# A change to a kernel

A Trainium2 kernel in Tile for eight cores. Each change is traced through the code before it is run; then its result is given, and at the end why.

## The inputs

From the reference program:

~~~python
D_MODEL = 1024
BATCH = 1
SEQ = 256
DEPTH = 2
CTX_LEN = 256
GRID_W = 64
HEAD_DIM = 64
ROPE_BASE = 10000.0
BLOCK = 128
A_HEADS = 8
A_KV = 2
WINDOW = 128
B_HEADS = 8
B_KV = 2
LRU_WIDTH = D_MODEL
LRU_BLOCKS = 16
LRU_BLOCK_DIM = LRU_WIDTH // LRU_BLOCKS
CONV_W = 4
LRU_C = 8.0
D_FF = 4 * D_MODEL
N_BRANCH = 3
ALPHA = (2 * DEPTH) ** 0.25
BETA = (8 * DEPTH) ** -0.25
LN_EPS = 1e-5
RMS_EPS = 1e-6
NEG_INF = -1e30
IN_COLS = (A_HEADS + 2 * A_KV + B_HEADS + 2 * B_KV) * HEAD_DIM + 2 * LRU_WIDTH + N_BRANCH * D_MODEL
kernel_name = "hybrid_parallel_gated_dit_block"
_drawn_inputs = setup_float32
def setup_float32(seed: int = 0) -> dict:
    key = jax.random.key(0)
    ks = jax.random.split(key, 32)
    f32 = jnp.float32
    L = DEPTH
    bd = LRU_BLOCK_DIM
    def nrm(k, shape, scale):
        return jax.random.normal(k, shape, f32) * scale
    u = jax.random.uniform(ks[17], (L, 2, LRU_WIDTH), f32, 0.9, 0.999)
    p = u ** (1.0 / LRU_C)
    c_lam = jnp.log(p) - jnp.log1p(-p)
    return {
        "x": nrm(ks[0], (BATCH, SEQ, D_MODEL), 1.0),
        "c": nrm(ks[1], (BATCH, D_MODEL), 1.0),
        "ctx": nrm(ks[2], (BATCH, CTX_LEN, D_MODEL), 1.0),
        "c_ctx": nrm(ks[3], (D_MODEL,), 1.0),
        "w_ada": nrm(ks[4], (L, D_MODEL, 6 * D_MODEL), D_MODEL ** -0.5),
        "b_ada": nrm(ks[5], (L, 6 * D_MODEL), 0.02),
        "w_in": nrm(ks[6], (L, D_MODEL, IN_COLS), D_MODEL ** -0.5),
        "a_sink": nrm(ks[7], (L, A_HEADS), 0.5),
        "b_q_gain": 1.0 + nrm(ks[8], (L, HEAD_DIM), 0.02),
        "b_k_gain": 1.0 + nrm(ks[9], (L, HEAD_DIM), 0.02),
        "c_conv_w": nrm(ks[10], (L, CONV_W, LRU_WIDTH), CONV_W ** -0.5),
        "c_conv_b": nrm(ks[11], (L, LRU_WIDTH), 0.02),
        "c_wr": nrm(ks[12], (L, 2, LRU_BLOCKS, bd, bd), bd ** -0.5),
        "c_br": nrm(ks[13], (L, 2, LRU_WIDTH), 0.02),
        "c_wi": nrm(ks[14], (L, 2, LRU_BLOCKS, bd, bd), bd ** -0.5),
        "c_bi": nrm(ks[15], (L, 2, LRU_WIDTH), 0.02),
        "c_lam": c_lam,
        "w_br_a": nrm(ks[18], (L, A_HEADS * HEAD_DIM, D_MODEL), BETA * (A_HEADS * HEAD_DIM) ** -0.5),
        "w_br_b": nrm(ks[19], (L, B_HEADS * HEAD_DIM, D_MODEL), BETA * (B_HEADS * HEAD_DIM) ** -0.5),
        "w_br_c": nrm(ks[20], (L, LRU_WIDTH, D_MODEL), BETA * LRU_WIDTH ** -0.5),
        "w_out": nrm(ks[21], (L, D_MODEL, D_MODEL), BETA * D_MODEL ** -0.5),
        "ln1_g": 1.0 + nrm(ks[22], (L, D_MODEL), 0.02),
        "ln1_b": nrm(ks[23], (L, D_MODEL), 0.02),
        "w_ff1": nrm(ks[24], (L, D_MODEL, D_FF), D_MODEL ** -0.5),
        "w_ff2": nrm(ks[25], (L, D_FF, D_MODEL), BETA * D_FF ** -0.5),
        "ln2_g": 1.0 + nrm(ks[26], (L, D_MODEL), 0.02),
        "ln2_b": nrm(ks[27], (L, D_MODEL), 0.02),
    }
def setup_float32(seed=0):
    import zlib
    import numpy as np
    out = dict(_drawn_inputs(seed))
    spreads = {}
    factors = {'a_sink': 179.496,
     'b_q_gain': 30.032,
     'b_k_gain': 29.766,
     'c_conv_b': 3.864,
     'c_br': 51.4,
     'c_bi': 25.645}
    for name, (base, spread) in spreads.items():
        noise = np.random.default_rng([zlib.crc32(name.encode()), seed]).standard_normal(out[name].shape)
        drawn = base * np.exp(spread * noise) if base else spread * noise
        out[name] = __import__('jax').numpy.asarray(drawn.astype(out[name].dtype))
    for name, factor in factors.items():
        out[name] = (out[name] * factor).astype(out[name].dtype)
    return out
def setup_inputs():
    return {k: jnp.asarray(v).astype(jnp.bfloat16) for k, v in setup_float32(0).items()}
~~~

## The kernel

This version passes the check below.

~~~python
import numpy as np
import ml_dtypes
import concourse.bass as bass
from concourse import mybir
BF = mybir.dt.bfloat16
F32 = mybir.dt.float32
ALU = mybir.AluOpType
AF = mybir.ActivationFunctionType
AX = mybir.AxisListType
ALPHA = 4.0 ** 0.25
LN_EPS = 1e-5
RMS_EPS = 1e-6
GROUPS = [list(range(8))]
def input_shard_spec():
    A = ("core_a", "core_b", "hbm")
    return {
        "c_conv_w": (None, None, A), "c_conv_b": (None, A),
        "c_br": (None, None, A), "c_bi": (None, None, A), "c_lam": (None, None, A),
        "c_wr": (None, None, A, None, None), "c_wi": (None, None, A, None, None),
        "w_br_a": (None, None, A), "w_br_b": (None, None, A), "w_br_c": (None, None, A),
        "w_out": (None, None, A), "w_ff1": (None, None, A), "w_ff2": (None, A, None),
        "ln1_g": (None, A), "ln1_b": (None, A), "ln2_g": (None, A), "ln2_b": (None, A),
        "a_sink": (None, A),
    }
def _consts():
    p = np.arange(128)
    d = p % 64
    inv = 10000.0 ** (-np.arange(16, dtype=np.float32) / 16)
    t = np.arange(256)
    pos = np.where((d < 32)[:, None], (t // 64)[None, :], (t % 64)[None, :]).astype(np.float32)
    ang = pos * inv[d % 16][:, None].astype(np.float32)
    perm = np.zeros((128, 128), np.float32)
    for m in range(128):
        if m % 32 < 16:
            perm[m + 16, m] = -1.0
        else:
            perm[m - 16, m] = 1.0
    ones = np.ones((128, 128), np.float32)
    ones[64:128, 0:64] = 0.0
    c32 = np.concatenate([np.cos(ang), np.sin(ang), perm, ones], 1).astype(np.float32)
    q = np.arange(128)[:, None]
    j = np.arange(128)[None, :]
    m0 = np.where(j > q, -1e30, 0.0)
    m1 = np.where(j < q, -1e30, 0.0)
    sel = np.zeros((128, 8))
    sel[:, [0, 2, 5, 7]] = 1
    s32 = np.zeros((128, 256))
    s32[0:32:2, 0:128] = -1.0 / 1024
    s32[1:32:2, 128:256] = -1.0 / 1024
    one = np.ones((128, 128))
    c16 = np.concatenate([np.eye(128), m0, m1, sel, one, s32], 1).astype(ml_dtypes.bfloat16)
    return c32, c16
def kernel(tc, ins, outs):
    nc = tc.nc
    V, S, G, T = nc.vector, nc.scalar, nc.gpsimd, nc.tensor
    out = outs[0]
    from contextlib import ExitStack
    es = ExitStack()
    with es:
        wp = es.enter_context(tc.sbuf_pool(name="wp", bufs=1))
        kp = es.enter_context(tc.sbuf_pool(name="kp", bufs=2))
        ps = es.enter_context(tc.psum_pool(name="ps", bufs=6))
        pt = es.enter_context(tc.psum_pool(name="pt", bufs=2))
        def W(shape, dt, name):
            return wp.tile(shape, dt, name=name)
        NOSYNC = mybir.DependencyInfo(mybir.DependencyClass.NoSync, mybir.DependencyReason.DATA)
        cur = {"load": None, "prev": [], "now": []}
        GELU, LNEXP = "gelu_apprx_tanh_and_others", "natural_log_exp_and_others"
        def phase(name):
            ld = S.preload_act_table_set(name)
            for i in cur["now"]:
                tc.add_manual_dep(ld.ins, i.ins.name, NOSYNC)
            if cur["load"] is not None:
                tc.add_manual_dep(ld.ins, cur["load"].ins.name, NOSYNC)
            cur["load"], cur["now"] = ld, []
        def act(*a, **kw):
            i = S.activation(*a, **kw)
            if cur["load"] is not None:
                tc.add_manual_dep(i.ins, cur["load"].ins.name, NOSYNC)
            cur["now"].append(i)
            return i
        rb = {}
        for nm in ("yab", "yc", "m", "r1"):
            for s in range(2):
                rb[nm, 0, s] = W([128, 8, 256], BF, f"rb_{nm}{s}")
            rb[nm, 1, 1] = rb[nm, 0, 0]
        for s in range(2):
            rb["ff", 0, s] = rb["yab", 0, s]
            rb["r2", 0, s] = rb["yc", 0, s]
        rb["yc", 1, 1] = rb["yab", 0, 1]
        rb["ff", 1, 1] = rb["m", 0, 1]
        rb["out", 1, 1] = rb["r1", 0, 1]
        for nm in ("s1", "s2"):
            for s in range(2):
                rb[nm, 0, s] = W([32, 256], BF, f"rb_{nm}{s}")
            rb[nm, 1, 1] = rb[nm, 0, 0]
        md1 = W([128, 8, 4], F32, "md1")
        md2 = {i: W([128, 8, 4], BF, f"md2{i}") for i in (0, 2)}
        shared = []
        for t in list(rb.values()) + [md1, md2[0], md2[2]]:
            if not any(t is u for u in shared):
                shared.append(t)
        cc = es.enter_context(tc.collective(replica_groups=GROUPS, shared_outs=[t[:] for t in shared], sems=32))
        semi = [0]
        def send(dst, src, pat, how="repeat"):
            sem = cc.sems[semi[0]]
            semi[0] += 1
            inc = cc.remote_dma_broadcast_einops(dst[:], src, remote_sem=sem, **{how: pat})
            trig = cc.last_trigger
            cc.wait_inc(sem, inc, acquire=[dst[:]])
            return trig
        SYNC = mybir.DependencyInfo(mybir.DependencyClass.Sync, mybir.DependencyReason.DATA)
        def after(trig, *loads):
            for ld in loads:
                tc.add_manual_dep(ld.ins, trig.ins.name, SYNC)
        AGP = "R p f -> S p R f"
        dma = nc.sync.dma_start
        adma = nc.scalar.dma_start
        pid = nc.sync.partition_id()
        kv = pid // 4
        own = bass.ds(pid * 128, 128)
        c32n, c16n = _consts()
        c32d = nc.inline_tensor(c32n, name="c32d")
        c16d = nc.inline_tensor(c16n, name="c16d")
        c16 = W([128, c16n.shape[1]], BF, "c16")
        c32 = W([128, c32n.shape[1]], F32, "c32")
        ident = c16[:, 0:128]
        masks = [c16[:, 128:256], c16[:, 256:384]]
        sel = [c16[:, 384:388], c16[:, 388:392]]
        ones16 = c16[:, 392:520]
        cosT, sinT, perm, ones = c32[:, 0:256], c32[:, 256:512], c32[:, 512:640], c32[:, 640:768]
        selmu, sele2 = c16[0:32, 520:648], c16[0:32, 648:776]
        onesb = ones[64:128, :]
        vr = W([64, 128], BF, "vr")
        crow = W([32, 128], BF, "crow")
        V.memset(vr[:], 1.0)
        V.memset(crow[:], 0.0)
        adma(out=crow[0:8, :], in_=ins["c_ctx"].rearrange("(k c) -> k c", c=128))
        adma(out=crow[8:16, :], in_=ins["c"].rearrange("o (k c) -> (o k) c", c=128))
        adma(out=c16[:], in_=c16d[:, :])
        wada = {}
        def alloc_ada(l):
            wada[l, False] = wp.tile([128, 8, 2, 128], BF, name="wadaA")
            wada[l, True] = wp.tile([128, 8, 4, 128], BF, name="wadaB")
        def load_ada(l, js):
            t = wada[l, js[0] > 1]
            v = ins["w_ada"][l].rearrange("(k p) (j c) -> p k j c", p=128, j=6)
            return [dma(out=t[:, :, j - 2 if j > 1 else j, :], in_=v[:, :, j, own]) for j in js]
        alloc_ada(0)
        load_ada(0, (1, 0))
        dma(out=crow[16:28, :], in_=ins["b_ada"].rearrange("l (j c) -> (l j) c", c=1024)[:, own])
        xn = wp.tile([128, 4, 1024], BF, name="xnw1")
        dma(out=xn[:, 0:2, :], in_=ins["ctx"][0].rearrange("(t p) c -> p t c", p=128))
        dma(out=xn[:, 2:4, :], in_=ins["x"][0].rearrange("(t p) c -> p t c", p=128))
        dma(out=vr[0:8, :], in_=ins["c_conv_w"].rearrange("l k c -> (l k) c"))
        dma(out=vr[8:10, :], in_=ins["c_conv_b"][:, :])
        dma(out=vr[10:14, :], in_=ins["c_br"].rearrange("l k c -> (l k) c"))
        dma(out=vr[14:18, :], in_=ins["c_bi"].rearrange("l k c -> (l k) c"))
        dma(out=vr[18:22, :], in_=ins["c_lam"].rearrange("l k c -> (l k) c"))
        win, wbrab, wbrc, wout, w1, w2 = [{} for _ in range(6)]
        def win_src(l):
            w = ins["w_in"][l]
            return (w[:, 1536:6656].rearrange("(k p) (t c) -> p k t c", p=128, t=5),
                    w[:, 0:1536].rearrange("(k p) (t c) -> p k t c", p=128, t=2))
        def load_wide(l, b):
            return dma(out=win[l][:, :, 384 + 128 * b:512 + 128 * b], in_=win_src(l)[0][:, :, b, own])
        def load_head(l, i):
            off = pid * 64 if i == 0 else kv * 64 + (512, 640)[i - 1]
            return [dma(out=win[l][:, :, 128 * i + 64 * b:128 * i + 64 * b + 64], in_=win_src(l)[1][:, :, b, bass.ds(off, 64)])
                    for b in range(2)]
        def load_br(l):
            wbrab[l] = W([128, 8, 128], BF, "wbrab")
            a = dma(out=wbrab[l][0:64], in_=ins["w_br_a"][l].rearrange("(h p) c -> p h c", p=64))
            b = dma(out=wbrab[l][64:128], in_=ins["w_br_b"][l].rearrange("(h p) c -> p h c", p=64))
            wbrc[l] = W([128, 8, 128], BF, "wbrc")
            c = dma(out=wbrc[l][:], in_=ins["w_br_c"][l].rearrange("(k p) c -> p k c", p=128))
            wout[l] = W([128, 8, 128], BF, "wout")
            d = dma(out=wout[l][:], in_=ins["w_out"][l].rearrange("(k p) c -> p k c", p=128))
            return [a, b, c, d]
        def load_w1(l):
            w1[l] = W([128, 8, 512], BF, "xnw1" if l else "w10")
            v = ins["w_ff1"][l].rearrange("(k p) c -> p k c", p=128)
            return [dma(out=w1[l][:, 4 * h:4 * h + 4], in_=v[:, 4 * h:4 * h + 4]) for h in range(2)]
        def load_w2(l):
            w2[l] = W([128, 4, 1024], BF, "hTw2" if l else "w20")
            v = ins["w_ff2"][l].rearrange("(k p) c -> p k c", p=128)
            return [dma(out=w2[l][:, 2 * h:2 * h + 2], in_=v[:, 2 * h:2 * h + 2]) for h in range(2)]
        bd = W([128, 4, 2, 128], BF, "bd")
        G.memset(bd[:], 0.0)
        vec = {i: W([128, 8, 4, 32], BF, f"vec{i}") for i in (0, 2)}
        vrow = W([128, 4, 2, 65], BF, "vrow")
        nmx = [W([128, 2, 128], BF, f"nmx{s}") for s in range(2)]
        xp = W([128, 2, 260], BF, "xp")
        for t in (nmx[0], nmx[1], xp, vec[0], vec[2]):
            G.memset(t[:], 0.0)
        G.memset(vrow[:], 1.0)
        win[0] = W([128, 8, 1024], BF, "win0")
        load_wide(0, 0)
        load_wide(0, 1)
        for i, n in enumerate(("ln1_g", "ln1_b", "ln2_g", "ln2_b")):
            dma(out=vr[22 + 2 * i:24 + 2 * i, :], in_=ins[n][:, :])
        dma(out=vr[58:60, 64:128], in_=ins["b_q_gain"][:, :])
        dma(out=vr[60:62, 64:128], in_=ins["b_k_gain"][:, :])
        snk = W([1, 2], BF, "snk")
        dma(out=snk[:], in_=ins["a_sink"].rearrange("l h -> h l"))
        def mmt():
            return ps.tile([128, 512], F32, name="mm")
        def tpt(shape, dt):
            return pt.tile(shape, dt, name="tp")
        phase(GELU)
        cps_ = tpt([128, 32], BF)
        T.transpose(cps_[:], crow[:], ident[0:32, 0:32])
        ct = W([128, 32], F32, "ct")
        V.tensor_copy(ct[:], cps_[:])
        cth = W([128, 16], F32, "cth")
        act(cth[:], ct[:, 0:16], AF.Tanh, scale=0.5)
        csl = W([128, 16], F32, "csl")
        V.scalar_tensor_tensor(out=csl[:], in0=cth[:], scalar=1.0, in1=ct[:, 0:16], op0=ALU.add, op1=ALU.mult)
        V.tensor_scalar(out=csl[:], in0=csl[:], scalar1=0.5, scalar2=None, op0=ALU.mult)
        chl = W([128, 8, 2, 2], BF, "chl")
        cv = csl[:].rearrange("p (v k) -> p k v", v=2)
        V.tensor_copy(chl[:, :, 0, :], cv)
        V.tensor_tensor(out=chl[:, :, 1, :], in0=cv, in1=chl[:, :, 0, :], op=ALU.subtract)
        mod = [W([128, 6, 2], F32, f"mod{l}") for l in range(2)]
        def ada(l, js):
            p = tpt([128, 24], F32)
            pv = p[:].rearrange("p (j h v) -> p j h v", j=6, h=2)
            for j in js:
                for k in range(8):
                    T.matmul(p[:, 4 * j:4 * j + 4], lhsT=wada[l, j > 1][:, k, j - 2 if j > 1 else j, :],
                             rhs=chl[:, k].rearrange("p h v -> p (h v)"), start=(k == 0), stop=(k == 7))
            j0, j1 = min(js), max(js) + 1
            mo = mod[l][:, j0:j1, :]
            V.tensor_tensor(out=mo, in0=pv[:, j0:j1, 0, :], in1=ct[:, 16 + 6 * l + j0:16 + 6 * l + j1].rearrange(
                "p (j o) -> p j o", o=1).broadcast_to([128, j1 - j0, 2]), op=ALU.add)
            V.tensor_tensor(out=mo, in0=mo, in1=pv[:, j0:j1, 1, :], op=ALU.add)
        ada(0, (1, 0))
        m1 = W([128, 4], F32, "m1")
        V.tensor_copy(m1[:, 0:2], mod[0][:, 0, :])
        V.tensor_scalar(out=m1[:, 2:4], in0=mod[0][:, 1, :], scalar1=1.0, scalar2=None, op0=ALU.add)
        t_md1 = send(md1, m1[:], AGP)
        ld = []
        for g, n in enumerate(("c_wr", "c_wi")):
            for b in range(2):
                ld.append(dma(out=bd[64 * b:64 * b + 64, :, g, 64 * b:64 * b + 64],
                              in_=ins[n][:, :, b].rearrange("l d i j -> i (l d) j")))
        ld += load_head(0, 0) + load_head(0, 1)
        ld.append(dma(out=c32[:], in_=c32d[:, :]))
        ld += load_head(0, 2)
        ld += load_ada(0, (3, 4, 2, 5))
        ld += [load_wide(0, b) for b in range(2, 5)]
        ld += load_w1(0)
        ld += load_br(0)
        xo = kp.tile([128, 4, 128], BF, name="xo", bufs=1)
        ld.append(dma(out=xo[:, 0:2, :], in_=ins["ctx"][0].rearrange("(t p) c -> p t c", p=128)[:, :, own]))
        ld.append(dma(out=xo[:, 2:4, :], in_=ins["x"][0].rearrange("(t p) c -> p t c", p=128)[:, :, own]))
        after(t_md1, *ld)
        hT = W([128, 8, 512], BF, "hTw2")
        for k in range(8):
            tp = tpt([128, 512], BF)
            for t in range(4):
                T.transpose(tp[:, 128 * t:128 * t + 128], xn[:, t, 128 * k:128 * k + 128], ident)
            if k % 2:
                V.tensor_copy(hT[:, k, :], tp[:])
            else:
                S.copy(hT[:, k, :], tp[:])
        for k in range(8):
            o = hT[:, k, 0:256]
            V.tensor_scalar(out=o, in0=o, scalar1=md1[:, k, 2:3], scalar2=md1[:, k, 0:1], op0=ALU.mult, op1=ALU.add)
            o = hT[:, k, 256:512]
            if k in (0, 2, 3, 5, 6):
                S.activation(o, o, AF.Identity, bias=md1[:, k, 1:2], scale=md1[:, k, 3:4])
            else:
                V.tensor_scalar(out=o, in0=o, scalar1=md1[:, k, 3:4], scalar2=md1[:, k, 1:2], op0=ALU.mult, op1=ALU.add)
        vps = tpt([128, 64], BF)
        T.transpose(vps[:], vr[:], ident[0:64, 0:64])
        vt = W([128, 64], F32, "vt")
        V.tensor_copy(vt[:], vps[:])
        hb = W([128, 8], F32, "hb")
        V.tensor_scalar(out=hb[:], in0=vt[:, 10:18], scalar1=0.5, scalar2=None, op0=ALU.mult)
        dg = W([128, 8, 128], BF, "dg")
        for i in range(8):
            G.tensor_scalar(out=dg[:, i, :], in0=ident, scalar1=vt[:, i:i + 1], scalar2=None, op0=ALU.mult)
        agb = W([128, 8], F32, "agb")
        V.tensor_scalar(out=agb[:], in0=vt[:, 22:30], scalar1=ALPHA, scalar2=None, op0=ALU.mult)
        hlm = W([4, 1], F32, "hlm")
        V.tensor_tensor(out=hlm[:], in0=c16[0:4, 2:3], in1=c16[0:4, 3:4], op=ALU.add)
        lnc = W([128, 2], F32, "lnc")
        V.memset(lnc[:, 0:1], float(np.log(0.5)))
        V.memset(lnc[:, 1:2], float(1.0 + 2.0 ** -23))
        rmsb = W([128, 1], F32, "rmsb")
        V.memset(rmsb[0:64, :], 1.0)
        V.memset(rmsb[64:128, :], RMS_EPS)
        sp = W([128, 4], F32, "sp")
        spt = W([128, 4], F32, "spt")
        lam = vt[:, 18:22]
        kcol = W([128, 4], F32, "kcol")
        sk = W([128, 2], F32, "sk")
        n8sk = W([128, 2], F32, "n8sk")
        snf = W([1, 2], F32, "snf")
        ax0 = kp.tile([128, 512], F32, name="ax", bufs=2)
        def late_vectors():
            S.activation(sp[:], lam, AF.Abs)
            act(sp[:], sp[:], AF.Exp, scale=-1.0)
            act(sp[:], sp[:], AF.Ln, bias=1.0)
            V.tensor_scalar(out=spt[:], in0=lam, scalar1=-1.0, scalar2=0.0, op0=ALU.mult, op1=ALU.max)
            V.tensor_tensor(out=sp[:], in0=sp[:], in1=spt[:], op=ALU.add)
            V.tensor_scalar(out=kcol[:], in0=sp[:], scalar1=-4.0, scalar2=None, op0=ALU.mult)
            V.tensor_copy(snf[:], snk[:])
            skp = tpt([128, 2], F32)
            T.matmul(skp[:], lhsT=ones[0:1, :], rhs=snf[:], start=True, stop=True)
            V.tensor_copy(sk[:], skp[:])
            V.tensor_scalar(out=n8sk[:], in0=sk[:], scalar1=-8.0, scalar2=None, op0=ALU.mult)
        def own_residual():
            tp = tpt([128, 512], BF)
            for t in range(4):
                T.transpose(tp[:, 128 * t:128 * t + 128], xo[:, t, :], ident)
            S.activation(ax0[:], tp[:], AF.Identity, scale=ALPHA)
        gs, bs = W([128, 3, 2], F32, "gs"), W([128, 3, 2], F32, "bs")
        g1h = W([128, 2, 2], F32, "g1h")
        gtmp = W([128, 3, 2], F32, "gtmp")
        def ln_set(i):
            ml, jsh, gcol = ((0, 3, 22), (1, 0, 26), (1, 3, 23))[i]
            G.tensor_scalar(out=gtmp[:, i, :], in0=mod[ml][:, jsh + 1, :], scalar1=1.0, scalar2=None, op0=ALU.add)
            G.tensor_scalar(out=gs[:, i, :], in0=gtmp[:, i, :], scalar1=vt[:, gcol:gcol + 1], scalar2=None, op0=ALU.mult)
            V.scalar_tensor_tensor(out=bs[:, i, :], in0=gtmp[:, i, :], scalar=vt[:, gcol + 2:gcol + 3],
                                   in1=mod[ml][:, jsh, :], op0=ALU.mult, op1=ALU.add)
            if i == 1:
                return None
            m2 = W([128, 4], BF, f"m2{i}")
            G.tensor_scalar(out=m2[:, 0:2], in0=gs[:, i, :], scalar1=-1.0, scalar2=None, op0=ALU.mult)
            G.tensor_copy(m2[:, 2:4], bs[:, i, :])
            t = send(md2[i], m2[:], AGP)
            for v in range(2):
                for h in range(2):
                    V.tensor_copy(vec[i][:, :, 2 * v + h, 0:1], md2[i][:, :, 2 * h + v:2 * h + v + 1])
            return t
        gsbs = {}
        def mk_gsbs(i, wt):
            t = gsbs[i] = W([128, 512], BF, f"gsbs{i}")
            p = mmt()
            for k in range(8):
                T.matmul(p[:], lhsT=vec[i][:, k].rearrange("p a b -> p (a b)"), rhs=wt[:, k, :], start=(k == 0), stop=(k == 7))
            S.copy(t[:], p[:])
        def ln_send(l, nm, s, r, gi):
            tr_ = None
            r16 = kp.tile([128, 256], BF, name="h", bufs=8)
            V.tensor_copy(r16[:], r)
            rq = kp.tile([128, 256], BF, name="h", bufs=8)
            S.activation(rq[:], r, AF.Square)
            sp_ = tpt([4, 256], F32)
            T.matmul(sp_[:], lhsT=sel[0], rhs=r16[:], start=True, stop=False)
            T.matmul(sp_[:], lhsT=sel[1], rhs=rq[:], start=False, stop=True)
            st = kp.tile([4, 2, 256], BF, name="st", bufs=2)
            V.tensor_copy(st[:, 0, :], sp_[:])
            V.scalar_tensor_tensor(out=st[:, 1, :], in0=st[:, 0, :], scalar=hlm[:, 0:1], in1=sp_[:], op0=ALU.mult, op1=ALU.subtract)
            ts_ = send(rb["s" + nm, l, s], st[:, 1, :], "R p f -> S (R p) f")
            if gi is not None:
                rt = kp.tile([128, 256], BF, name="h", bufs=8)
                V.tensor_scalar(out=rt[:], in0=r, scalar1=gs[:, gi, s:s + 1], scalar2=None, op0=ALU.mult)
                tr_ = send(rb["r" + nm, l, s], rt[:], AGP)
            return tr_, ts_
        def ln_recv(l, nm, s, corr_wanted):
            st = rb["s" + nm, l, s]
            p = mmt()
            T.matmul(p[:, 0:256], lhsT=selmu, rhs=st[:], start=True, stop=True)
            T.matmul(p[:, 256:512], lhsT=sele2, rhs=st[:], start=True, stop=True)
            mu, e2 = p[:, 0:256], p[:, 256:512]
            b = 64 * s
            corr = None
            var = kp.tile([128, 256], F32, name="var")
            S.activation(var[:], mu, AF.Square)
            if corr_wanted:
                corr = kp.tile([128, 256], BF, name="corr")
                S.copy(corr[b:b + 32, :], mu[b:b + 32, :])
            V.scalar_tensor_tensor(out=var[:], in0=var[:], scalar=-1.0, in1=e2, op0=ALU.mult, op1=ALU.add)
            V.tensor_scalar(out=var[:], in0=var[:], scalar1=0.0, scalar2=LN_EPS, op0=ALU.max, op1=ALU.add)
            act(var[:], var[:], AF.Ln)
            if corr_wanted:
                act(corr[b + 32:b + 64, :], var[b + 32:b + 64, :], AF.Exp, scale=0.5)
            rstd = kp.tile([128, 256], F32, name="rstd")
            act(rstd[:], var[:], AF.Exp, scale=-0.5)
            return dict(mu=mu, rstd=rstd, corr=corr)
        def ln_norm(r, st):
            t = kp.tile([128, 256], F32, name="f1", bufs=6)
            V.tensor_tensor(out=t[:], in0=r, in1=st["mu"], op=ALU.subtract)
            V.tensor_tensor(out=t[:], in0=t[:], in1=st["rstd"][:], op=ALU.mult)
            return t
        def affine(dst, t, g, b):
            V.tensor_scalar(out=dst, in0=t[:], scalar1=g, scalar2=b, op0=ALU.mult, op1=ALU.add)
        pend = []
        def layer(l, src, ax):
            streams = (1,) if l else (0, 1)
            lo0 = 256 if l else 0
            def proj(c0, ss):
                if l == 0:
                    p = mmt()
                    for k in range(8):
                        T.matmul(p[:], lhsT=win[l][:, k, c0:c0 + 128], rhs=hT[:, k, :], start=(k == 0), stop=(k == 7))
                    return [(p[:], 0, 512)]
                res = []
                for s in ss:
                    p = mmt()
                    for k in range(8):
                        T.matmul(p[:, 0:256], lhsT=win[l][:, k, c0:c0 + 128], rhs=src(k, s), start=(k == 0), stop=(k == 7))
                    res.append((p[:, 0:256], 256 * s, 256 * s + 256))
                return res
            zq = kp.tile([128, 512], F32, name="zq", bufs=1)
            zk = kp.tile([128, 512], F32, name="zk", bufs=1)
            def do_xr(ss):
                for p, lo, hi in proj(384, ss):
                    for s in range(lo // 256, hi // 256):
                        V.tensor_copy(xp[:, s, 1:257], p[:, 256 * s - lo:256 * s - lo + 256])
            def do_z(z, c0, ss, gcol):
                pieces = proj(c0, ss)
                for p, lo, hi in pieces:
                    V.tensor_scalar(out=z[:, lo:hi], in0=p, scalar1=gcol, scalar2=None, op0=ALU.mult)
                return pieces
            def do_v(ss):
                for s in ss:
                    for t in (2 * s, 2 * s + 1):
                        p = tpt([128, 128], F32)
                        for k in range(8):
                            lh = src(k, s)[:, 128 * (t % 2):128 * (t % 2) + 128]
                            T.matmul(p[:], lhsT=lh, rhs=win[l][:, k, 256:384], start=(k == 0), stop=(k == 7))
                        V.tensor_copy(vrow[:, t, :, 0:64], p[:].rearrange("p (h d) -> p h d", h=2))
            if l:
                phase(GELU)
                do_xr((0,))
                do_xr((1,))
            else:
                do_xr((0, 1))
            gl = kp.tile([128, 512], F32, name="gl", bufs=1)
            yrp = proj(512, (1,))
            cps = mmt()
            for s in range(2):
                for j in range(4):
                    T.matmul(cps[:, 256 * s:256 * s + 256], lhsT=dg[:, 4 * l + j, :], rhs=xp[:, s, j:j + 256],
                             start=(j == 0), stop=(j == 3))
            xc = kp.tile([128, 512], BF, name="xc", bufs=1)
            V.tensor_scalar(out=xc[:], in0=cps[:], scalar1=vt[:, 8 + l:9 + l], scalar2=None, op0=ALU.add)
            for p, lo, hi in yrp:
                act(gl[:, lo:hi], p, AF.Gelu_apprx_tanh)
            tr, ti = [], []
            for d in range(2):
                for g, lst in ((0, tr), (1, ti)):
                    p = mmt()
                    T.matmul(p[:], lhsT=bd[:, 2 * l + d, g, :], rhs=xc[:], start=True, stop=True)
                    t = kp.tile([128, 512], F32, name=f"t{g}{d}", bufs=1)
                    act(t[:], p[:], AF.Tanh, bias=hb[:, 4 * g + 2 * l + d:4 * g + 2 * l + d + 1], scale=0.5)
                    lst.append(t)
            def rms(pieces, c0):
                sq = kp.tile([128, 512], F32, name="f2", bufs=3)
                for p, lo, hi in pieces:
                    S.activation(sq[64:128, lo:hi], p[64:128, :], AF.Square)
                p = mmt()
                T.matmul(p[:, c0:512], lhsT=onesb, rhs=sq[64:128, c0:512], start=True, stop=True)
                rs = kp.tile([128, 512], F32, name="f2", bufs=3)
                act(rs[:, c0:512], p[:, c0:512], AF.Ln, bias=rmsb[:], scale=1.0 / 64)
                act(rs[:, c0:512], rs[:, c0:512], AF.Exp, scale=-0.5)
                return rs
            def rope(z):
                p2 = mmt()
                T.matmul(p2[:, 0:256], lhsT=perm, rhs=z[:, 256:512], start=True, stop=True)
                t1 = kp.tile([128, 256], F32, name="f1", bufs=6)
                V.tensor_tensor(out=t1[:], in0=p2[:, 0:256], in1=sinT, op=ALU.mult)
                G.tensor_tensor(out=z[:, 256:512], in0=z[:, 256:512], in1=cosT, op=ALU.mult)
                V.tensor_tensor(out=z[:, 256:512], in0=t1[:], in1=z[:, 256:512], op=ALU.add)
            def scaled(z, rs, c0, name):
                o = kp.tile([128, 512], BF, name=name, bufs=1)
                V.tensor_tensor(out=o[:, c0:512], in0=z[:, c0:512], in1=rs[:, c0:512], op=ALU.mult)
                return o
            gt = kp.tile([128, 3, 512], BF, name="gt", bufs=1)
            def gate(j):
                for p, lo, hi in proj(640 + 128 * j, (1,)):
                    S.copy(gt[:, j, lo:hi], p)
            qg, kg = vt[:, 58 + l:59 + l], vt[:, 60 + l:61 + l]
            phase(LNEXP)
            if l == 0:
                rq_ = rms(do_z(zq, 0, (0, 1), qg), 0)
                rope(zq)
                rk_ = rms(do_z(zk, 128, (0, 1), kg), 0)
                rope(zk)
                do_v((0, 1))
                late_vectors()
            else:
                rk_ = rms(do_z(zk, 128, (0, 1), kg), 0)
                rope(zk)
                rq_ = rms(do_z(zq, 0, (1,), qg), 256)
                rope(zq)
                do_v((0,))
                do_v((1,))
            qT = scaled(zq, rq_, lo0, "qT")
            kT = scaled(zk, rk_, 0, "kT")
            if l == 0:
                ada(0, (3, 4, 2, 5))
                G.tensor_scalar(out=g1h[:, 0, :], in0=mod[0][:, 2, :], scalar1=0.5, scalar2=None, op0=ALU.mult)
                t_md2 = ln_set(0)
                alloc_ada(1)
                load_ada(1, (1, 0))
                load_ada(1, (2, 3, 4, 5))
            gate(0)
            if l:
                gate(1)
                gate(2)
                mk_gsbs(2, w1[1])
            HS = (slice(0, 64), slice(64, 128))
            def att_max(s):
                nk = 256 * (s + 1)
                q0 = 256 * s
                mx = kp.tile([128, 2, 2], F32, name="mx", bufs=4)
                for qt in range(2):
                    for h in range(2):
                        p = mmt()
                        msk = h == 0 and s == 1
                        T.matmul(p[:, 0:nk], lhsT=qT[HS[h], q0 + 128 * qt:q0 + 128 * qt + 128], rhs=kT[HS[h], 0:nk],
                                 start=True, stop=not msk)
                        if msk:
                            c = 256 + 128 * (1 - qt)
                            T.matmul(p[:, c:c + 128], lhsT=ident, rhs=masks[qt], start=False, stop=True)
                        V.reduce_max(out=mx[:, h, qt:qt + 1], in_=p[:, 0:nk], axis=AX.X)
                nm = nmx[s]
                V.tensor_scalar(out=nm[:, :, 0:1], in0=mx[:, 0, :].rearrange("p (a b) -> p a b", b=1), scalar1=-1.0,
                                scalar2=n8sk[:, l:l + 1], op0=ALU.mult, op1=ALU.min)
                V.tensor_scalar(out=nm[:, :, 64:65], in0=mx[:, 1, :].rearrange("p (a b) -> p a b", b=1), scalar1=-1.0,
                                scalar2=None, op0=ALU.mult)
                tp = tpt([128, 256], BF)
                for qt in range(2):
                    T.transpose(tp[:, 128 * qt:128 * qt + 128], nm[:, qt, :], ident)
                nmT = kp.tile([128, 256], BF, name="h", bufs=8)
                V.tensor_copy(nmT[:], tp[:])
                es = kp.tile([128, 2], F32, name="es", bufs=4)
                act(es[:], nm[:, :, 0:1].rearrange("p a b -> p (a b)"), AF.Exp, bias=sk[:, l:l + 1], scale=0.125)
                return nmT, es
            def att_prob(s, nmT):
                q = slice(256 * s, 256 * s + 256)
                pT = [kp.tile([128, 2 * (s + 1), 256], BF, name=f"pT{s}{h}", bufs=1) for h in range(2)]
                for c2 in range(s + 1):
                    for h in range(2):
                        p = mmt()
                        for e in range(2):
                            c = 2 * c2 + e
                            o = p[:, 256 * e:256 * e + 256]
                            msk = h == 0 and c2 == 1
                            T.matmul(o, lhsT=kT[HS[h], 128 * c:128 * c + 128], rhs=qT[HS[h], q], start=True, stop=False)
                            T.matmul(o, lhsT=ones16[HS[h], :], rhs=nmT[HS[h], :], start=False, stop=not msk)
                            if msk:
                                qt = 1 - e
                                T.matmul(o[:, 128 * qt:128 * qt + 128], lhsT=ident, rhs=masks[1 - qt], start=False, stop=True)
                        act(pT[h][:, 2 * c2:2 * c2 + 2, :].rearrange("p a b -> p (a b)"), p[:], AF.Exp, scale=0.125)
                return pT
            def att_out(s, pT, es):
                nch = 2 * (s + 1)
                yps = ps.tile([128, 2, 2, 65], F32, name="mm")
                for h in range(2):
                    for qt in range(2):
                        for c in range(nch):
                            T.matmul(yps[:, qt, h, :], lhsT=pT[h][:, c, 128 * qt:128 * qt + 128], rhs=vrow[:, c, h, :],
                                     start=(c == 0), stop=(c == nch - 1))
                dn = kp.tile([128, 2, 2], F32, name="dn", bufs=4)
                V.tensor_tensor(out=dn[:, :, 0:1], in0=yps[:, :, 0, 64:65], in1=es[:].rearrange("p (a b) -> p a b", b=1), op=ALU.add)
                V.tensor_copy(dn[:, :, 1:2], yps[:, :, 1, 64:65])
                V.reciprocal(dn[:], dn[:])
                y = kp.tile([128, 2, 2, 64], BF, name="h", bufs=8)
                V.tensor_tensor(out=y[:], in0=yps[:, :, :, 0:64], in1=dn[:].rearrange("p a (b o) -> p a b o", o=1).broadcast_to([128, 2, 2, 64]), op=ALU.mult)
                tp = tpt([128, 256], BF)
                for qt in range(2):
                    T.transpose(tp[:, 128 * qt:128 * qt + 128], y[:, qt].rearrange("p h d -> p (h d)"), ident)
                yT = kp.tile([128, 256], BF, name="h", bufs=8)
                S.copy(yT[:], tp[:])
                return send(rb["yab", l, s], yT[:], AGP)
            mxs = {s: att_max(s) for s in streams}
            trig = {}
            if l == 0:
                gate(1)
                trig["yab", 0] = att_out(0, att_prob(0, mxs[0][0]), mxs[0][1])
                gate(2)
                mk_gsbs(0, w1[0])
            pl = att_prob(1, mxs[1][0])
            hsum = []
            for d in range(2):
                a, u = tr[d], ti[d]
                kc = kcol[:, 2 * l + d:2 * l + d + 1]
                act(a[:], a[:], AF.Exp, bias=kc, scale=kc)
                if l == 0:
                    G.tensor_tensor(out=u[:], in0=u[:], in1=xc[:], op=ALU.mult)
                    G.tensor_tensor(out=u[:], in0=u[:], in1=xc[:], op=ALU.add)
                else:
                    V.scalar_tensor_tensor(out=u[:], in0=u[:], scalar=1.0, in1=xc[:], op0=ALU.add, op1=ALU.mult)
                q = kp.tile([128, 512], F32, name="f2", bufs=3)
                S.activation(q[:], a[:], AF.Square)
                act(q[:], q[:], AF.Ln, bias=lnc[:, 1:2], scale=-1.0)
                act(q[:], q[:], AF.Exp, scale=0.5, bias=lnc[:, 0:1])
                V.tensor_tensor(out=u[:], in0=u[:], in1=q[:], op=ALU.mult)
                h = kp.tile([128, 512], F32, name=("zq", "zk")[d], bufs=1)
                if d == 0:
                    V.tensor_tensor_scan(out=h[:], data0=a[:], data1=u[:], initial=0.0, op0=ALU.mult, op1=ALU.add)
                else:
                    V.tensor_tensor_scan(out=h[:, 0:256][:, ::-1], data0=a[:, 0:256][:, ::-1], data1=u[:, 0:256][:, ::-1],
                                         initial=0.0, op0=ALU.mult, op1=ALU.add)
                    V.tensor_tensor_scan(out=h[:, 256:512][:, ::-1], data0=a[:, 256:512][:, ::-1], data1=u[:, 256:512][:, ::-1],
                                         initial=h[:, 0:1], op0=ALU.mult, op1=ALU.add)
                hsum.append(h)
            yc = kp.tile([128, 512], BF, name="yc", bufs=1)
            V.tensor_tensor(out=hsum[0][:, lo0:512], in0=hsum[0][:, lo0:512], in1=hsum[1][:, lo0:512], op=ALU.add)
            V.tensor_tensor(out=yc[:, lo0:512], in0=hsum[0][:, lo0:512], in1=gl[:, lo0:512], op=ALU.mult)
            for s in streams:
                trig["yc", s] = send(rb["yc", l, s], yc[:, 256 * s:256 * s + 256], AGP)
            trig["yab", 1] = att_out(1, pl, mxs[1][1])
            phase(GELU)
            for s in streams:
                g3 = gt[:, :, 256 * s:256 * s + 256]
                act(g3, g3, AF.Tanh, scale=0.5)
            phase(LNEXP)
            if l == 0:
                own_residual()
                after(trig["yab", 1], *load_w2(0))
            r = kp.tile([128, 512], F32, name="r", bufs=1)
            for s in streams:
                sl = slice(256 * s, 256 * s + 256)
                ya, yc_ = rb["yab", l, s], rb["yc", l, s]
                pa, pb, pc = mmt(), mmt(), mmt()
                for k in range(8):
                    T.matmul(pc[:, 0:256], lhsT=wbrc[l][:, k, :], rhs=yc_[:, k, :], start=(k == 0), stop=(k == 7))
                for k in range(8):
                    T.matmul(pa[:, 0:256], lhsT=wbrab[l][0:64, k, :], rhs=ya[0:64, k, :], start=(k == 0), stop=(k == 7))
                    T.matmul(pb[:, 0:256], lhsT=wbrab[l][64:128, k, :], rhs=ya[64:128, k, :], start=(k == 0), stop=(k == 7))
                m = kp.tile([128, 256], BF, name="h", bufs=8)
                ta = [kp.tile([128, 256], F32, name="f1", bufs=6) for _ in range(3)]
                for j, p in enumerate((pa, pb, pc)):
                    V.scalar_tensor_tensor(out=ta[j][:], in0=gt[:, j, sl], scalar=1.0, in1=p[:, 0:256], op0=ALU.add, op1=ALU.mult)
                V.tensor_tensor(out=ta[0][:], in0=ta[0][:], in1=ta[1][:], op=ALU.add)
                V.tensor_tensor(out=m[:], in0=ta[0][:], in1=ta[2][:], op=ALU.add)
                trig["m", s] = send(rb["m", l, s], m[:], AGP)
            for s in streams:
                sl = slice(256 * s, 256 * s + 256)
                po = mmt()
                for k in range(8):
                    T.matmul(po[:, 0:256], lhsT=wout[l][:, k, :], rhs=rb["m", l, s][:, k, :], start=(k == 0), stop=(k == 7))
                V.scalar_tensor_tensor(out=r[:, sl], in0=po[:, 0:256], scalar=g1h[:, l, s:s + 1], in1=ax[:, sl],
                                       op0=ALU.mult, op1=ALU.add)
                trig["r1", s], trig["s1", s] = ln_send(l, "1", s, r[:, sl], 2 * l)
            if l == 0:
                win[1] = W([128, 8, 1024], BF, "win1")
                after(trig["s1", 1], load_wide(1, 0), load_wide(1, 1), *load_head(1, 1), *load_head(1, 0), *load_head(1, 2),
                      load_wide(1, 2), load_wide(1, 3))
            ap = W([128, 16, 512], BF, "win0")
            aT, part = ap[:, 0:4, :], ap[:, 4:12, :]
            ax1 = kp.tile([128, 512], F32, name="ax", bufs=2)
            rs2 = {}
            nax = kp.tile([128, 512], F32, name="ax", bufs=2) if l == 0 else None
            rr = kp.tile([128, 512], F32, name="r", bufs=1)
            def mlp1(s):
                sl = slice(256 * s, 256 * s + 256)
                st = ln_recv(l, "1", s, True)
                for f in range(4):
                    p = mmt()
                    fs = slice(128 * f, 128 * f + 128)
                    for k in range(8):
                        T.matmul(p[:, 0:256], lhsT=w1[l][:, k, fs], rhs=rb["r1", l, s][:, k, :], start=(k == 0), stop=False)
                    T.matmul(p[:, 0:256], lhsT=gsbs[2 * l][64 * s:64 * s + 64, fs], rhs=st["corr"][64 * s:64 * s + 64, :],
                             start=False, stop=True)
                    u = kp.tile([128, 256], F32, name="f1", bufs=6)
                    S.activation(u[:], p[:, 0:256], AF.Relu)
                    V.tensor_tensor(out=aT[:, f, sl], in0=u[:], in1=u[:], op=ALU.mult)
                q2 = rs2[s] = kp.tile([128, 256], F32, name="rs2")
                S.activation(q2[:], st["rstd"][:], AF.Square)
                affine(ax1[:, sl], ln_norm(r[:, sl], st), agb[:, l:l + 1], agb[:, 2 + l:3 + l])
            def mlp2(s):
                sl = slice(256 * s, 256 * s + 256)
                for m_ in range(8):
                    p = mmt()
                    for f in range(4):
                        T.matmul(p[:, 0:256], lhsT=w2[l][:, f, 128 * m_:128 * m_ + 128], rhs=aT[:, f, sl], start=(f == 0), stop=(f == 3))
                    if m_ % 2:
                        V.tensor_copy(part[:, m_, sl], p[:, 0:256])
                    else:
                        S.copy(part[:, m_, sl], p[:, 0:256])
                trig["ff", s] = send(rb["ff", l, s], part[:, :, sl], "R p S f -> S p R f", how="rearrange")
            def post(s):
                sl = slice(256 * s, 256 * s + 256)
                p = mmt()
                for k in range(8):
                    T.matmul(p[:, 0:256], lhsT=ident, rhs=rb["ff", l, s][:, k, :], start=(k == 0), stop=(k == 7))
                t = kp.tile([128, 256], F32, name="f1", bufs=6)
                V.tensor_tensor(out=t[:], in0=p[:, 0:256], in1=rs2[s][:], op=ALU.mult)
                V.scalar_tensor_tensor(out=rr[:, sl], in0=t[:], scalar=mod[l][:, 5, s:s + 1], in1=ax1[:, sl], op0=ALU.mult, op1=ALU.add)
                ln_send(l, "2", s, rr[:, sl], None)
            def norm2(s):
                sl = slice(256 * s, 256 * s + 256)
                st = ln_recv(l, "2", s, False)
                t = ln_norm(rr[:, sl], st)
                if l == 0:
                    h = kp.tile([128, 256], BF, name="h", bufs=8)
                    affine(h[:], t, gs[:, 1, s:s + 1], bs[:, 1, s:s + 1])
                    trig["r2", s] = send(rb["r2", 0, s], h[:], AGP)
                    affine(nax[:, sl], t, agb[:, 4:5], agb[:, 6:7])
                else:
                    xo_ = kp.tile([128, 256], BF, name="h", bufs=8)
                    affine(xo_[:], t, vt[:, 26 + l:27 + l], vt[:, 28 + l:29 + l])
                    tp = tpt([128, 256], BF)
                    for t in range(2):
                        T.transpose(tp[:, 128 * t:128 * t + 128], xo_[:, 128 * t:128 * t + 128], ident)
                    xr_ = kp.tile([128, 256], BF, name="h", bufs=8)
                    V.tensor_copy(xr_[:], tp[:])
                    send(outv, xr_[:].rearrange("p (t c) -> p t c", t=2), "R p t c -> S p t R c")
            if l == 0:
                mlp1(0)
                ada(1, (1, 0))
                ada(1, (2, 3, 4, 5))
                G.tensor_scalar(out=g1h[:, 1, :], in0=mod[1][:, 2, :], scalar1=0.5, scalar2=None, op0=ALU.mult)
                ln_set(1)
                mlp2(0)
                mlp1(1)
                post(0)
                mlp2(1)
                norm2(0)
                post(1)
                norm2(1)
                after(trig["ff", 0], load_wide(1, 4), *load_w1(1), *load_w2(1))
                after(trig["r2", 1], *load_br(1))
                ln_set(2)
            else:
                mlp1(1)
                mlp2(1)
                post(1)
                norm2(1)
            return nax
        outv = rb["out", 1, 1][:].rearrange("p a b -> p (a b)").rearrange("p (t r c) -> p t r c", t=2, r=8)
        nax = layer(0, lambda k, s: hT[:, k, 256 * s:256 * s + 256], ax0)
        layer(1, lambda k, s: rb["r2", 0, s][:, k, :], nax)
        dma(out=out[0].rearrange("(t p) c -> p t c", p=128), in_=rb["out", 1, 1][:].rearrange("p a b -> p (a b)").rearrange("p (t f) -> p t f", t=2))
~~~

## The check

Each version is built for the chip and then run in the instruction-level simulator with its race detector on. The run must end, and the outputs must be finite and agree with the reference within bounds. A version can fail by a data race, a semaphore race, a deadlock, NaN or inf, wrong values, a read of memory that it has not written, or a refusal by the build. The simulator fills memory that was never written with NaN and refuses most reads of bytes that still belong to an earlier tile. Tile gives a tile its slot at its first write; tiles of one tag take their slots in the order in which the code first writes them, while other ready work may be reordered; a deadlock over slots is found when the kernel is built.

## Change 1, to the kernel above

~~~diff
--- before.py
+++ after.py
@@ -196,7 +196,6 @@
         G.memset(vrow[:], 1.0)
         win[0] = W([128, 8, 1024], BF, "win0")
         load_wide(0, 0)
-        load_wide(0, 1)
         for i, n in enumerate(("ln1_g", "ln1_b", "ln2_g", "ln2_b")):
             dma(out=vr[22 + 2 * i:24 + 2 * i, :], in_=ins[n][:, :])
         dma(out=vr[58:60, 64:128], in_=ins["b_q_gain"][:, :])
@@ -237,9 +236,9 @@
         ada(0, (1, 0))
         m1 = W([128, 4], F32, "m1")
         V.tensor_copy(m1[:, 0:2], mod[0][:, 0, :])
-        V.tensor_scalar(out=m1[:, 2:4], in0=mod[0][:, 1, :], scalar1=1.0, scalar2=None, op0=ALU.add)
+        i_m1 = V.tensor_scalar(out=m1[:, 2:4], in0=mod[0][:, 1, :], scalar1=1.0, scalar2=None, op0=ALU.add)
         t_md1 = send(md1, m1[:], AGP)
-        ld = []
+        ld = [load_wide(0, 1)]
         for g, n in enumerate(("c_wr", "c_wi")):
             for b in range(2):
                 ld.append(dma(out=bd[64 * b:64 * b + 64, :, g, 64 * b:64 * b + 64],
@@ -254,7 +253,8 @@
         xo = kp.tile([128, 4, 128], BF, name="xo", bufs=1)
         ld.append(dma(out=xo[:, 0:2, :], in_=ins["ctx"][0].rearrange("(t p) c -> p t c", p=128)[:, :, own]))
         ld.append(dma(out=xo[:, 2:4, :], in_=ins["x"][0].rearrange("(t p) c -> p t c", p=128)[:, :, own]))
-        after(t_md1, *ld)
+        ld += load_w2(0)
+        after(i_m1, *ld)
         hT = W([128, 8, 512], BF, "hTw2")
         for k in range(8):
             tp = tpt([128, 512], BF)
@@ -320,24 +320,24 @@
         g1h = W([128, 2, 2], F32, "g1h")
         gtmp = W([128, 3, 2], F32, "gtmp")
         def ln_set(i):
+            E = V if i == 1 else G
             ml, jsh, gcol = ((0, 3, 22), (1, 0, 26), (1, 3, 23))[i]
-            G.tensor_scalar(out=gtmp[:, i, :], in0=mod[ml][:, jsh + 1, :], scalar1=1.0, scalar2=None, op0=ALU.add)
-            G.tensor_scalar(out=gs[:, i, :], in0=gtmp[:, i, :], scalar1=vt[:, gcol:gcol + 1], scalar2=None, op0=ALU.mult)
+            E.tensor_scalar(out=gtmp[:, i, :], in0=mod[ml][:, jsh + 1, :], scalar1=1.0, scalar2=None, op0=ALU.add)
+            E.tensor_scalar(out=gs[:, i, :], in0=gtmp[:, i, :], scalar1=vt[:, gcol:gcol + 1], scalar2=None, op0=ALU.mult)
             V.scalar_tensor_tensor(out=bs[:, i, :], in0=gtmp[:, i, :], scalar=vt[:, gcol + 2:gcol + 3],
                                    in1=mod[ml][:, jsh, :], op0=ALU.mult, op1=ALU.add)
             if i == 1:
                 return None
             m2 = W([128, 4], BF, f"m2{i}")
-            G.tensor_scalar(out=m2[:, 0:2], in0=gs[:, i, :], scalar1=-1.0, scalar2=None, op0=ALU.mult)
-            G.tensor_copy(m2[:, 2:4], bs[:, i, :])
-            t = send(md2[i], m2[:], AGP)
-            for v in range(2):
-                for h in range(2):
-                    V.tensor_copy(vec[i][:, :, 2 * v + h, 0:1], md2[i][:, :, 2 * h + v:2 * h + v + 1])
-            return t
+            E.tensor_scalar(out=m2[:, 0:2], in0=gs[:, i, :], scalar1=-1.0, scalar2=None, op0=ALU.mult)
+            E.tensor_copy(m2[:, 2:4], bs[:, i, :])
+            return send(md2[i], m2[:], AGP)
         gsbs = {}
         def mk_gsbs(i, wt):
             t = gsbs[i] = W([128, 512], BF, f"gsbs{i}")
+            for v in range(2):
+                for h in range(2):
+                    G.tensor_copy(vec[i][:, :, 2 * v + h, 0:1], md2[i][:, :, 2 * h + v:2 * h + v + 1])
             p = mmt()
             for k in range(8):
                 T.matmul(p[:], lhsT=vec[i][:, k].rearrange("p a b -> p (a b)"), rhs=wt[:, k, :], start=(k == 0), stop=(k == 7))
@@ -498,7 +498,7 @@
                 t_md2 = ln_set(0)
                 alloc_ada(1)
                 load_ada(1, (1, 0))
-                load_ada(1, (2, 3, 4, 5))
+                load_ada(1, (3, 4))
             gate(0)
             if l:
                 gate(1)
@@ -575,7 +575,6 @@
                 gate(1)
                 trig["yab", 0] = att_out(0, att_prob(0, mxs[0][0]), mxs[0][1])
                 gate(2)
-                mk_gsbs(0, w1[0])
             pl = att_prob(1, mxs[1][0])
             hsum = []
             for d in range(2):
@@ -614,7 +613,10 @@
             phase(LNEXP)
             if l == 0:
                 own_residual()
-                after(trig["yab", 1], *load_w2(0))
+                ada(1, (1, 0))
+                ada(1, (3, 4))
+                ln_set(1)
+                ln_set(2)
             r = kp.tile([128, 512], F32, name="r", bufs=1)
             for s in streams:
                 sl = slice(256 * s, 256 * s + 256)
@@ -632,6 +634,8 @@
                 V.tensor_tensor(out=ta[0][:], in0=ta[0][:], in1=ta[1][:], op=ALU.add)
                 V.tensor_tensor(out=m[:], in0=ta[0][:], in1=ta[2][:], op=ALU.add)
                 trig["m", s] = send(rb["m", l, s], m[:], AGP)
+            if l == 0:
+                mk_gsbs(0, w1[0])
             for s in streams:
                 sl = slice(256 * s, 256 * s + 256)
                 po = mmt()
@@ -706,20 +710,18 @@
                     send(outv, xr_[:].rearrange("p (t c) -> p t c", t=2), "R p t c -> S p t R c")
             if l == 0:
                 mlp1(0)
-                ada(1, (1, 0))
-                ada(1, (2, 3, 4, 5))
-                G.tensor_scalar(out=g1h[:, 1, :], in0=mod[1][:, 2, :], scalar1=0.5, scalar2=None, op0=ALU.mult)
-                ln_set(1)
                 mlp2(0)
+                after(trig["ff", 0], load_wide(1, 4), *load_ada(1, (2, 5)), *load_w1(1))
                 mlp1(1)
                 post(0)
                 mlp2(1)
                 norm2(0)
                 post(1)
+                ada(1, (2,))
+                ada(1, (5,))
+                G.tensor_scalar(out=g1h[:, 1, :], in0=mod[1][:, 2, :], scalar1=0.5, scalar2=None, op0=ALU.mult)
                 norm2(1)
-                after(trig["ff", 0], load_wide(1, 4), *load_w1(1), *load_w2(1))
-                after(trig["r2", 1], *load_br(1))
-                ln_set(2)
+                after(trig["r2", 1], *load_br(1), *load_w2(1))
             else:
                 mlp1(1)
                 mlp2(1)
~~~

### Trace

1. The hunks, in order.
 - `load_wide(0, 1)` (win0 columns 512:640) moves into `ld`.
 - `m1`'s second write is named `i_m1`. `ld` gains `load_w2(0)` (tag w20), and `after` hangs on `i_m1` instead of `t_md1`.
 - `ln_set` uses VectorE when i is 1. The `vec` copies leave it and go to GpSimd inside `mk_gsbs`.
 - In layer 0, `load_ada(1, (3, 4))` replaces `(2, 3, 4, 5)`.
 - `mk_gsbs(0, ...)` moves to after the `m` sends.
 - `ada(1, (1, 0))`, `ada(1, (3, 4))`, `ln_set(1)` and `ln_set(2)` move to after `own_residual()`.
 - `load_wide(1, 4)`, the new `load_ada(1, (2, 5))` and `load_w1(1)` follow `mlp2(0)`. `ada(1, (2,))`, `ada(1, (5,))` and the `g1h` write follow `post(1)`. `load_w2(1)` now hangs on `trig["r2", 1]`.

2. Does the dependency on `i_m1` form a cycle? `i_m1` needs `mod[0][:, 1, :]`, so `ada(0, (1, 0))`, which needs `wadaA`, `crow`, `c16` and `chl`. Their DMAs (`load_ada(0, (1, 0))`, the `b_ada` rows and three on the scalar queue) are all issued before any member of `ld`. Nothing that `i_m1` reads comes from `ld`, since `c32` is not used in that path. `act` results already supply `.ins`, so a VectorE result as target has the same form. `load_wide` returns one DMA and goes in as a list element; `load_w2` returns a list and is added with `+=`. No cycle.

3. Does anyone read `win[0]` block b=1 before its load? `proj(512, (1,))` is the first reader, and its code lies after the load. Tile orders it as a read after a write. `do_xr` reads 384:512, from `load_wide(0, 0)`. `w2[0]` has the tag w20 for layer 0 only, in the bufs=1 pool, so an earlier first write displaces no tile.

4. Layer 1 ada weights. `alloc_ada(1)` makes second tiles of wadaA and wadaB. The second wadaB tile is first written by `load_ada(1, (3, 4))`: `js[0]` is 3, so `wada[1, True]`, positions j-2 = 1 and 2. The first wadaB tile's last readers are the matmuls of `ada(0, (3, 4, 2, 5))`, earlier in the code, so its release does not depend on the later load.

 Does `ada(1, (3, 4))` read an unwritten position? For j=3 it reads position 1 and for j=4 position 2, both loaded. PSUM columns 12:16 and 16:20 are written. j0=3 and j1=5, so `pv[:, 3:5]` covers just those columns, and `ct` columns 25:27 are the matching bias. `ada(1, (1, 0))` reads wadaA positions 1 and 0, both loaded, and columns 0:8 of its own tile.

5. The late pieces. `load_ada(1, (2, 5))` picks True by 2 > 1 and writes positions 0 and 3. `ada(1, (2,))` reads position 0 into columns 8:12; j0=2, j1=3; the shapes are [128,1,2] for `mo`, `pv[:, 2:3, 0, :]` and the broadcast of `ct[:, 24:25]`. `ada(1, (5,))` reads position 3 into columns 20:24, with `ct[:, 27:28]`. Each group is k=0 start to k=7 stop in turn in its bank, so the rule in the Trainium skill's PSUM page on two open groups in one bank is not touched. Each VectorE add has one PSUM input.

6. Are all `mod[1]` columns present before use? `ln_set(1)` reads columns 1 and 0, and `ln_set(2)` reads 4 and 3; both follow their `ada` calls. `g1h[:, 1, :]` reads column 2 after `ada(1, (2,))`, and layer 1's `post` reads column 5. `gs[:, 1]` and `bs[:, 1]`, read in `norm2(0)` and `norm2(1)`, come from `ln_set(1)` earlier. Row 2 of `gs` is first read in layer 1's `ln_send`. All writes precede.

7. Does moving `md2[2]`'s send upset semaphores? `send` takes `cc.sems[semi[0]]` and steps, so every send has its own index; the number of sends is unchanged and all cores run the same order. `md2[2]` is its own shared tile with no alias, sent once, so an early arrival from a fast core overwrites nothing. Its source `m22` needs only local work and weight loads, so no core's send waits on a later receipt.

8. The `vec` copies on GpSimd. Operands are SBUF bf16, [128,8,1] on both sides; PSUM is not involved. `vec` was zeroed by `G.memset`. The read of `md2[i]` follows the `wait_inc` with `acquire=[dst[:]]` in `send`, so the order lies in tracked tiles. `mk_gsbs(0, w1[0])` stands before `mlp1(0)`, the first reader of `gsbs[0]`; `mk_gsbs(2, w1[1])` in layer 1 follows `ln_set(2)` and `load_w1(1)`.

9. Slots. The mm tag has six: pa, pb, pc for two streams, then gsbs, then po. Each earlier tile is drained by VectorE ops that need only itself, `gt` and received data, so the seventh tile waits for stream 0's sums only. The pt pool has two: `own_residual`, then the two `ada` tiles, each drained by ScalarE or VectorE directly. After `post(1)` the `sp_` tile is drained before the `ada` tiles need its slot.

10. Shared weight tags. `w1[1]` takes xnw1, last read by the `xn` transposes. `w2[1]` takes hTw2, last read by layer 0's projections. The `load_br(1)` tiles take slots last read in the merge and `wout` matmuls. The sync queue meets waits in the order s1 of stream 1, ff of stream 0, r2 of stream 1. Does r2 of stream 1 need a load queued behind it? It needs `post(1)`, `ada` results from earlier loads and `w2[0]`, all ahead. No cycle. `trig["ff", 0]` and `trig["r2", 1]` are set before use.

11. Cross-core aliases such as `rb["ff", 0, s]` over `rb["yab", 0, s]` hold because an ff send follows receipt of r1 and s1 from every core, which follows that core's reads of yab. Those sends and reads keep their data chain. `md1` and `md2` take no part in it.

12. Weighed: the riskiest new access is the split of `wada[1, True]`, half loaded when first used. It closes because `ada(1, (3, 4))` touches positions 1 and 2 and `load_ada(1, (2, 5))` fills 0 and 3 before `ada(1, (2,))`. Nothing found fails; the forecast is a pass.

Verdict before the run: it passes the check (chance of passing: 88 in 100).

### Result

The version passed the check.

## Why change 1 passed

A near version read memory that it had not written, or went out of bounds:

~~~text
concourse.bass_interp.WorkerFailure: Worker process crashed during simulation: 1 (exit code 1), 2 (exit code 1), 3 (exit code 1), 4 (exit code 1), 6 (exit code 1), 7 (exit code 1), 8 (exit code 1)
Worker 1 raised RuntimeError: Attempt to read data for sbuf tensor wadaB_546 (id: 88) accessed memory that's potentially conflicting with
- wadaB_136 (line 144, id: 26)
(The other workers' errors are in this exception's `raised`, and on stderr.)
~~~

From that version to this one:

~~~diff
--- before.py
+++ after.py
@@ -712,4 +712,5 @@
                 mlp1(0)
                 mlp2(0)
+                after(trig["ff", 0], load_wide(1, 4), *load_ada(1, (2, 5)), *load_w1(1))
                 mlp1(1)
                 post(0)
@@ -721,5 +722,4 @@
                 G.tensor_scalar(out=g1h[:, 1, :], in0=mod[1][:, 2, :], scalar1=0.5, scalar2=None, op0=ALU.mult)
                 norm2(1)
-                after(trig["ff", 0], load_wide(1, 4), *load_ada(1, (2, 5)), *load_w1(1))
                 after(trig["r2", 1], *load_br(1), *load_w2(1))
             else:
~~~

The weak place is the layer 1 `wadaB` tile, which this change fills in two parts. `alloc_ada(1)` makes it, and `load_ada(1, (3, 4))` is its first write, covering positions 1 and 2 and taking the slot of layer 0's `wadaB`. Positions 0 and 3 then still hold layer 0's weights until `load_ada(1, (2, 5))` writes them. `ada(1, (2,))` reads position 0 and `ada(1, (5,))` position 3.

In this version the load stands after `mlp2(0)`, before both calls in code order, so Tile records each read after the write and makes the matmuls wait for the DMA.

In the near version the same `after(...)` line stood after `norm2(1)`, behind both `ada` calls. With no earlier write of those positions, the reads had no producer to wait for. The message says so: a read of `wadaB_546` met bytes of `wadaB_136`. It names no position; likely position 0, through `ada(1, (2,))`. Before the change one `load_ada(1, (2, 3, 4, 5))` filled the whole tile ahead of every reader.

The deciding rule, that the simulator refuses most reads of bytes that still belong to an earlier tile, is stated with the check and shown by the message. On a chip the near version would likely use layer 0's weights (not run).

The trace in hindsight. Steps 4, 5 and 12 decided it: they split `wada[1, True]` into positions 1 and 2, then 0 and 3, and placed each load before its reader. That is the pair the near version breaks.

Step 6 is false in "Row 2 of `gs` is first read in layer 1's `ln_send`". The first read is inside `ln_set(2)`, where `m2[:, 0:2]` is made from `gs[:, i, :]` with i = 2; the write still precedes it.

The pass settles, for the simulator, the slot and queue-order doubts of steps 9 and 10 and the alias doubt of step 11. No step rested on left-out lines.

To carry over. When one load of a tile that reuses a slot is split into parts, check position by position that each part's load stands in the code before the first read of that part; the first part's write already gives the tile the old bytes of the rest.
